# A change to a kernel

A Trainium2 kernel in raw Bass. Each change is traced through the code before it is run; then its result is given, and at the end why.

## The inputs

From the reference program:

~~~python
D_MODEL = 2048
BATCH = 1
SEQ = 256
DEPTH = 2
N_MEM = 256
MEM_HEADS = 4
MEM_HEAD_DIM = 128
MEM_WIDTH = MEM_HEADS * MEM_HEAD_DIM
MIX_WIDTH = D_MODEL
TOKEN_WIDTH = MIX_WIDTH - MEM_WIDTH
POOL_GROUPS = 4
POOL_WINDOWS = (2, 4, 8, 16)
POOL_GROUP_DIM = TOKEN_WIDTH // POOL_GROUPS
MLA_HEADS = 12
QK_NOPE_DIM = 128
QK_ROPE_DIM = 64
V_HEAD_DIM = 128
Q_LORA_RANK = 512
KV_LORA_RANK = 512
ROPE_THETA = 10000.0
Q_BLOCK = 128
MLA_SCALE = (QK_NOPE_DIM + QK_ROPE_DIM) ** -0.5
MLA_IN_WIDTH = Q_LORA_RANK + KV_LORA_RANK + QK_ROPE_DIM + MEM_WIDTH
MLA_OUT_WIDTH = MLA_HEADS * V_HEAD_DIM + MEM_WIDTH
D_FF = 5632
CONV_WIDTH = 3
N_POOL_LAYERS = (DEPTH + 1) // 2
N_MLA_LAYERS = DEPTH // 2
ALPHA = (2 * DEPTH) ** 0.25
BETA = (8 * DEPTH) ** -0.25
LN_EPS = 1e-5
RMS_EPS = 1e-6
kernel_name = "hybrid_pool_mla_memory_encoder"
~~~

The reference program's inputs, by name, type and shape:

~~~text
x: float32 [1, 256, 2048]
mem: float32 [1, 256, 2048]
positions: int32 [1, 256]
pool_w_in: float32 [1, 2048, 2048]
pool_group_w: float32 [1, 4, 384, 384]
pool_scale: float32 [1, 1536]
pool_w_out: float32 [1, 2048, 2048]
mla_w_in: float32 [1, 2048, 1600]
mla_q_norm_g: float32 [1, 512]
mla_kv_norm_g: float32 [1, 512]
mla_w_uq: float32 [1, 512, 2304]
mla_w_uk: float32 [1, 512, 1536]
mla_w_uv: float32 [1, 512, 1536]
mla_w_out: float32 [1, 2048, 2048]
mem_w_kv: float32 [2, 2048, 1024]
ln1_g: float32 [2, 2048]
ln1_b: float32 [2, 2048]
ln2_g: float32 [2, 2048]
ln2_b: float32 [2, 2048]
ffn_w_up: float32 [2, 2048, 11264]
ffn_conv_w: float32 [2, 3, 11264]
ffn_conv_b: float32 [2, 11264]
ffn_w_down: float32 [2, 5632, 2048]
~~~

## The kernel

This version passes the check below. Parts that the changes do not touch are left out, as marked.

~~~python
from contextlib import ExitStack
import concourse.bass as bass
from concourse import mybir
P = 128
F32 = mybir.dt.float32
F32R = mybir.dt.float32r
I32 = mybir.dt.int32
ALU = mybir.AluOpType
ACT = mybir.ActivationFunctionType
AX_X = mybir.AxisListType.X
RING = 4
UNIT = 1024
BANK = 512
HEAD = 128
ROPE = 64
WINDOWS = (2, 4, 8, 16)
PAD = 8
MAGIC = 1.5 * 2.0 ** 23
TWO_PI_PARTS = (6.28125, 1.9350051879882812e-03, 3.0199159819e-07)
class Steps:
    def __init__(self, engine, sem):
        self.engine, self.sem, self.n, self.turn = engine, sem, 0, 0
    def done(self, instruction):
        instruction.then_inc(self.sem, 1)
        self.n += 1
        return self.n
    def wait(self, n=None):
        self.engine.wait_ge(self.sem, (self.n if n is None else n) + self.turn)
    def loop(self, i, per_turn):
        self.first, self.per_turn = self.n, per_turn
        self.turn = i * per_turn
    def end_loop(self, turns):
        assert self.n - self.first == self.per_turn, (self.n - self.first, self.per_turn)
        self.turn = 0
        self.n = self.first + self.per_turn * turns
def encoder_trunk(nc, x, mem, positions, pool_w_in, pool_group_w, pool_scale, pool_w_out, mla_w_in,
                  mla_q_norm_g, mla_kv_norm_g, mla_w_uq, mla_w_uk, mla_w_uv, mla_w_out, mem_w_kv,
                  ln1_g, ln1_b, ln2_g, ln2_b, ffn_w_up, ffn_conv_w, ffn_conv_b, ffn_w_down, inv_freq, out):
    _, S, D = x.shape
    DEPTH = ffn_w_up.shape[0]
    FF = ffn_w_down.shape[1]
    KC = D // P
    FC = FF // P
    TB = S // P
    MEM_HEADS = mem_w_kv.shape[2] // (2 * HEAD)
    MLA_HEADS = mla_w_uk.shape[2] // HEAD
    QL = mla_w_uq.shape[1]
    LC = QL // P
    POOL_CH = D - MEM_HEADS * HEAD
    POOL_CHUNKS = POOL_CH // P
    GC = POOL_CHUNKS // len(WINDOWS)
    ALPHA = (2 * DEPTH) ** 0.25
    MEM_SCALE = HEAD ** -0.5
    MLA_SCALE = (HEAD + ROPE) ** -0.5
    assert (S, D, DEPTH, FC, MEM_HEADS, MLA_HEADS, LC) == (256, 2048, 2, 44, 4, 12, 4)
    UG = KC // 2
    DG = FC // 2
    FG = FC // 4
    U_IN0 = 2 * UG
    U_K = [0, U_IN0 + 4 * UG]
    U_GW = U_K[1] + UG
    U_OUT = [U_GW + 6, 0]
    U_V = [UG, U_OUT[0] + 4 * UG]
    U_UP = [U_V[1] + UG, 0]
    U_DOWN = [U_UP[0] + 2 * FG * UG, 0]
    U_IN1 = U_DOWN[0] + 4 * DG
    U_UQ = U_IN1 + 3 * UG + 2
    U_QR = U_UQ + 6
    U_UK = U_QR + 3
    U_UV = U_UK + 6
# ... lines 71 to 73 left out
    U_END = U_DOWN[1] + 4 * DG
    G_IN0, G_GW, G_OUT0 = 2, 7, 10
    G_K, G_V = [0, 6], [1, G_OUT0 + 4]
# ... lines 77 to 79 left out
    G_UQ = G_IN1 + 4
    G_QR = G_UQ + 3
    G_UK = G_QR + 2
    G_UV = G_UK + 3
    G_OUT1 = G_UV + 3
    G_OUT = [G_OUT0, G_OUT1]
    G_UP = [G_UP0, G_OUT1 + 4]
    G_DOWN = [G_DOWN0, G_OUT1 + 4 + 2 * FG]
    H_K, H_IN0 = [0, 5], 1
    H_GW = H_K[1] + 1
    H_OUT = [H_GW + 3, 0]
    H_UP = [H_OUT[0] + 3, 0]
    H_DOWN = [H_UP[0] + 2 * FG, 0]
    H_IN1 = H_DOWN[0] + 3
    H_UQ = H_IN1 + 4
    H_QR = H_UQ + 3
    H_UK = H_QR + 2
# ... lines 97 to 99 left out
    kv_scratch = nc.dram_tensor("kv_scratch", (P, 8 * S), F32, kind="Internal").ap()
    with ExitStack() as ctx:
        def sb(name, shape, dt=F32):
            return ctx.enter_context(nc.sbuf_tensor(name, shape, dt))
        def sem(name):
            return ctx.enter_context(nc.semaphore(name))
# ... lines 106 to 109 left out
        KB = 1024
# ... lines 111 to 114 left out
        XY = base0
        AR = XY + KC * 2 * S * 4
        TR = AR + FC * 2 * S * 4
        assert nc.sbuf_base == TR + 3088 * 4, (nc.sbuf_base, TR)
        def at(name, shape, offset, dt=F32):
            return nc.alloc_sbuf_tensor_at(name, shape, dt, offset=offset)
        xy = at("xy", [P, KC, 2 * S], XY, F32R)
        act_hl = at("act_hl", [P, FC, 2 * S], AR, F32R)
        first_half = [at(f"first_half{k}", [P, 4, S], o) for k, o in ((0, AR + 32 * KB), (1, XY), (2, AR), (3, XY))]
        squares = [at(f"squares{k}", [P, 4, S], o + 4 * KB) for k, o in ((0, AR + 32 * KB), (1, XY), (2, AR), (3, XY))]
        sum_d = [at(f"sum_d{k}", [P, 4, S], o + 8 * KB) for k, o in ((0, AR + 32 * KB), (1, XY), (2, AR), (3, XY))]
        sum_dd = [at(f"sum_dd{k}", [P, 4, S], o + 12 * KB) for k, o in ((0, AR + 32 * KB), (1, XY), (2, AR), (3, XY))]
        mem_hl = at("mem_hl", [P, KC, 2 * S], AR, F32R)
        mem_rows = at("mem_rows", [P, TB, D], AR + 32 * KB)
        kv_mem = [at(f"kv_mem{l}", [P, 2, 4 * S], o) for l, o in ((0, AR + 49 * KB), (1, AR + 57 * KB))]
        x_rows = at("x_rows", [P, TB, D], AR + 65 * KB)
        conv_rows = at("conv_rows", [FC * 2, DEPTH, 4, P], AR + 81 * KB)
        ln_rows = at("ln_rows", [P, P], AR + 85 * KB)
        misc_rows = at("misc_rows", [POOL_CHUNKS + 2 * LC, P], AR + 85 * KB + 512)
        pos_i = at("pos_i", [P, S], AR + 86 * KB, I32)
        angle = at("angle", [P, S], AR + 87 * KB)
        turns = at("turns", [P, S], TR + 8 * KB)
        q_mem = [at("q_mem0", [P, 4, S], AR + 32 * KB + 13056), at("q_mem1", [P, 4, S], AR + 74 * KB)]
        u_pad = at("u_pad", [P, POOL_CHUNKS, S + 2 * PAD], AR + 32 * KB)
        win = [at(f"win{k}", [P, GC, S + 2 * PAD], TR + KB + 3264 * k) for k in range(2)]
        y_pool = [at(f"y_pool{k}", [P, 4, S], AR + (32 + 4 * k) * KB) for k in range(2)]
        pooled = at("pooled", [P, POOL_CHUNKS, 2 * S], AR + 65 * KB, F32R)
# ... lines 142 to 145 left out
        k_rope = at("k_rope", [P, 1, S], AR + 24 * KB)
        k_swap = at("k_swap", [P, 1, S], AR + 25 * KB)
        q_rope = at("q_rope", [P, MLA_HEADS // 2, S], AR + 26 * KB)
        q_swap = at("q_swap", [P, MLA_HEADS // 2, S], AR + 32 * KB)
        q_nope = at("q_nope", [P, MLA_HEADS, S], AR + 38 * KB)
        k_nope = at("k_nope", [P, MLA_HEADS, S], AR + 50 * KB)
        v_mla = at("v_mla", [P, TB, MLA_HEADS * HEAD], AR + 62 * KB)
        kv_back = at("kv_back", [P, 2, 4 * S], AR + 78 * KB)
        out_rows = at("out_rows", [P, TB, D], AR)
        h_pad = at("h_pad", [P, 4, S + 2], TR)
        gate = at("gate", [P, 4, S], TR + 4128)
        val = at("val", [P, 4, S], TR + 4128 + 4 * KB)
        probs = [at(f"probs{k}", [P, TB, S], TR + KB + 2 * KB * k) for k in range(3)]
        probs_t = [at(f"probs_t{k}", [P, TB, S], TR + 7 * KB + 2 * KB * k) for k in range(2)]
        soft = at("soft", [P, 4, 2 * 16], TR + 11 * KB)
        shift, mean, var, std, rstd, mean_sq, fold_a = [at(n, [P, S], TR + KB * k) for k, n in enumerate(
            ["shift", "mean", "var", "std", "rstd", "mean_sq", "fold_a"])]
        fold_b = at("fold_b", [P, 2, S], TR + 7 * KB)
        conv_col = sb("conv_col", [P, DEPTH, 4, 2 * FC])
        ln_col = sb("ln_col", [P, 4, DEPTH, KC])
        misc_col = sb("misc_col", [P, POOL_CHUNKS + 2 * LC])
        ident = sb("ident", [P, P])
        ones = sb("ones", [P, P])
        cos_t = sb("cos_t", [P, 1, S])
        sin_t = sb("sin_t", [P, 1, S])
        sign = sb("sign", [P, 1])
# ... lines 172 to 176 left out
        ps = ctx.enter_context(nc.psum_tensor("ps", [P, 8, BANK], F32))
# ... lines 178 to 208 left out
        neg_max = sem("neg_max")
# ... lines 210 to 251 left out
        pool_step = sem("pool_step")
        block = ctx.enter_context(nc.Block())
        def bank_set(g):
            return (g % 2) * 4
        def first_cols(g, nb=4):
            return ps[:, bank_set(g):bank_set(g) + nb, 0:S]
        def second_cols(g, nb=4):
            return ps[:, bank_set(g):bank_set(g) + nb, S:2 * S]
        def stat_banks(k):
            b = bank_set(LN_AT[k][4]) + 2
            return b, b + 1
        def head_bank(l, kind, n):
            n = {"scores": n % 3, "turned": 3 + n % 3, "out": 6 + n % 2}[kind]
            return (n + 4 * (1 - l)) % 8
        def wide(t, n):
            return t.to_broadcast([P, n, S])
        LN_AT = [(0, 0, U_OUT[0], UG, G_OUT[0], H_OUT[0]), (0, 1, U_DOWN[0], DG, G_DOWN[0], H_DOWN[0]),
                 (1, 0, U_OUT[1], UG, G_OUT[1], H_OUT[1]), (1, 1, U_DOWN[1], DG, G_DOWN[1], H_DOWN[1])]
        OUT_TURN = POOL_CHUNKS // 2
        SINGLES = 4
        PIECES = [(c, 1) for c in range(SINGLES)] + [(c, 2) for c in range(SINGLES, KC, 2)]
        NP = len(PIECES)
        EARLY = 3
        U_NEXT = [U_V[1], U_IN1, U_UP[1], U_END]
        def pieces_in(j):
            return sum(c <= 2 * j + 1 for c, _ in PIECES)
        def splits_after(k, p):
            if k == 0:
                return min(U_NEXT[0] + RING + 2 + p, U_UP[0] + RING + 2)
            first_left = RING if p > 1 else RING - 1
            return U_NEXT[k] + max(first_left, min(PIECES[p][0] // 2, RING + 2 if k != 1 else KC))
        HEADS = [[("mem", h) for h in range(MEM_HEADS)],
                 [("mem", h) for h in range(MEM_HEADS)] + [("mla", h) for h in range(MLA_HEADS)]]
        HEAD0 = [0, MEM_HEADS]
        def y_chunk(l, n):
            kind, h = HEADS[l][n]
            return POOL_CHUNKS + h if kind == "mem" else h
        def n_loads(u):
            if U_QR <= u < U_QR + 3:
                return LC
            return 2 if U_GW <= u < U_GW + 6 or U_IN1 + 2 * UG <= u < U_IN1 + 2 * UG + 2 or U_UQ <= u < U_QR else 1
        def landed(u):
            return 16 * sum(n_loads(v) for v in range(u % RING, u + 1, RING))
        @block.sync
        def _(sp):
            def load(u, src, turn=0):
                s = u % RING
                if u >= RING:
                    sp.wait_ge(lo_ready, u - RING + 1 + turn)
                sp.dma_start(raw[:, s, :].rearrange("p (a b) -> p a b", a=2), src).then_inc(raw_landed[s], 16)
            def load_parts(u, parts):
                s = u % RING
                assert len(parts) == n_loads(u)
                sp.wait_ge(lo_ready, u - RING + 1)
                for cols, n, src in parts:
                    if cols is None:
                        dst = raw[:, s, :].rearrange("p (c w) -> p c w", c=8)[:, :, n * ROPE:(n + 1) * ROPE]
                    else:
                        dst = raw[:, s, cols].rearrange("p (a b) -> p a b", a=n)
                    sp.dma_start(dst, src).then_inc(raw_landed[s], 16)
            def rows(w):
                return w.rearrange("(c p) n -> p c n", p=P)
            def load_groups(u0, w, cols, n_units, first=0):
                for g, c in enumerate(cols):
                    for j in range(n_units):
                        r = 2 * ((j + first) % n_units)
                        load(u0 + g * n_units + j, rows(w)[:, r:r + 2, c:c + 512])
            def load_group_loop(u0, w, n_groups, n_units):
                with sp.Fori(0, n_groups // 2) as i:
                    for g in range(2):
                        for j in range(n_units):
                            load(u0 + g * n_units + j,
                                 rows(w)[:, 2 * j:2 * j + 2,
                                         bass.ds(i * 1024 + g * 512, 512)],
                                 i * (2 * n_units))
# ... lines 327 to 358 left out
            def load_ffn(l):
                with sp.Fori(0, FG) as i:
                    for h in range(2):
                        for j in range(UG):
                            load(U_UP[l] + h * UG + j,
                                 rows(ffn_w_up[l])[:, 2 * j:2 * j + 2, bass.ds(i * 512 + h * FF, 512)], i * (2 * UG))
                load_group_loop(U_DOWN[l], ffn_w_down[l], 4, DG)
# ... lines 366 to 410 left out
            def skip(n):
                state[0] = n
            return to, skip
        @block.scalar
        def _(act):
            step = Steps(act, act_step)
            def split(u, turn, turn16):
                s = u % RING
                act.wait_ge(raw_landed[s], landed(u) + turn16)
                if u >= RING:
                    act.wait_ge(units_done, u - RING + 1 + turn)
                act.activation(w_hi[:, s, :], raw[:, s, :], ACT.Copy).then_inc(hi_ready, 1)
            split_to, skip_to = walk(act, split)
            def half_out(e, g, dst, nb=4):
                split_to(e + RING)
                act.wait_ge(units_done, e)
                act.activation(dst, first_cols(g, nb), ACT.Copy).then_inc(halves, 1)
# ... lines 428 to 436 left out
            def memory_keys(l):
                half_out(U_K[l] + UG, G_K[l], kv_mem[l][:, 0, :].rearrange("p (a b) -> p a b", a=4))
# ... lines 439 to 443 left out
                act.activation(res[:, 2 * j:2 * j + 2, :], bank, ACT.Copy)
                act.activation(xy[:, 2 * j:2 * j + 2, 0:S], bank, ACT.Copy).then_inc(x_hi, 1)
            def attention(l):
                heads, h0 = HEADS[l], HEAD0[l]
                n = len(heads)
                for s in range(n + 3):
                    if s < n:
                        scale = MEM_SCALE if heads[s][0] == "mem" else MLA_SCALE
                        act.wait_ge(neg_max, h0 + s + 1)
                        if s >= 3:
                            act.wait_ge(probs_turned, h0 + s - 2)
                        for t in range(TB):
                            ins = act.activation(probs[s % 3][:, t, :], ps[:, head_bank(l, "scores", s), t * S:(t + 1) * S], ACT.Exp,
                                                 bias=soft[:, 1, 2 * s + t:2 * s + t + 1], scale=scale,
                                                 accum_out=soft[:, 2, 2 * s + t:2 * s + t + 1])
                        ins.then_inc(exps, 1)
                    if 2 <= s < n + 2:
                        h = s - 2
                        act.wait_ge(probs_turned, h0 + h + 1)
                        if h >= 2:
                            act.wait_ge(heads_out, h0 + h - 1)
                        act.activation(probs_t[h % 2][:].rearrange("p a b -> p (a b)"),
                                       ps[:, head_bank(l, "turned", h), :], ACT.Copy).then_inc(probs_t_ready, 1)
                    if s >= 3:
                        h = s - 3
                        act.wait_ge(heads_out, h0 + h + 1)
                        act.activation(xy[:, y_chunk(l, h), 0:S], ps[:, head_bank(l, "out", h), 0:S],
                                       ACT.Copy).then_inc(y_hi, 1)
            def layer_norm(k):
                l, which, u0, n_units, g0, _ = LN_AT[k]
                for g in range(3):
                    if g:
                        act.wait_ge(evacuated, g0 + g)
                    if g == 1:
                        split_to(u0 + 2 * n_units + 1)
                        act.wait_ge(stat_done, 3 * k + 1)
                        act.activation(shift[:], ps[:, stat_banks(k)[0], 0:S], ACT.Copy, scale=1.0 / 512) \
                            .then_inc(shift_ready, 1)
                    half_out(u0 + (g + 1) * n_units, g0 + g, first_half[k][:])
                    if g == 1:
                        for gg, dst in ((0, sum_dd[k]), (1, squares[k])):
                            split_to(u0 + 2 * n_units + RING + gg + 1)
                            act.wait_ge(shifted, 4 * k + gg + 1)
                            act.activation(dst[:], res[:, 4 * gg:4 * gg + 4, :], ACT.Square).then_inc(squared, 1)
                    if g == 2:
                        act.wait_ge(sq_used, 2 * k + 1)
                        act.wait_ge(evacuated, g0 + 3)
                        act.activation(squares[k][:], res[:, 8:12, :], ACT.Square).then_inc(squared, 1)
                step.wait()
                step.done(act.activation(sqrt_warm[:], eps[:], ACT.Sqrt))
                split_to(u0 + 4 * n_units + RING - 1)
                act.wait_ge(sq_used, 2 * k + 2)
                for h in range(2):
                    act.wait_ge(shifted, 4 * k + 3 + h)
                    act.activation(squares[k][:, 2 * h:2 * h + 2, :], res[:, 12 + 2 * h:14 + 2 * h, :],
                                   ACT.Square).then_inc(squared, 1)
                if k == 0:
                    split_to(U_NEXT[0] + RING + 1)
                act.wait_ge(var_ready, k + 1)
                act.activation(std[:], var[:], ACT.Sqrt, bias=eps[:, 0:1]).then_inc(std_ready, 1)
                if k == 0:
                    split_to(U_NEXT[0] + RING + 2)
                gain, bias = ln_col[:, 2 * which, l, :], ln_col[:, 2 * which + 1, l, :]
                def add_bias(p):
                    c = PIECES[p][0]
                    if k < 3:
                        act.wait_ge(x_ready, KC // 2 + NP * k + p + 1)
                    act.activation(res[:, c, :], res[:, c, :], ACT.Identity, bias=bias[:, c:c + 1]).then_inc(affine, 1)
                for p, (c0, n) in enumerate(PIECES):
                    if p == SINGLES and k < 3:
                        add_bias(p - 1)
                    act.wait_ge(normed, NP * k + p + 1)
                    if n == 2:
                        for c in range(c0, c0 + n):
                            ins = act.activation(res[:, c, :], res[:, c, :], ACT.Identity, scale=gain[:, c:c + 1],
                                                 bias=bias[:, c:c + 1])
                        ins.then_inc(affine, 1)
                        if k < 3:
                            act.wait_ge(affine, NP * k + p + 1)
                            act.activation(xy[:, c0:c0 + n, 0:S], res[:, c0:c0 + n, :], ACT.Copy).then_inc(x_hi, 1)
                    elif k == 3:
                        add_bias(p)
                    else:
                        act.activation(xy[:, c0, 0:S], res[:, c0, :], ACT.Identity, bias=bias[:, c0:c0 + 1]) \
                            .then_inc(x_hi, 1)
                        if p:
                            add_bias(p - 1)
                    split_to(splits_after(k, p))
            def ffn(l):
                u0 = U_UP[l]
                A = RING + 2
# ... lines 535 to 538 left out
                    def ahead(a, b):
                        for j in range(a, b):
                            split(u0 + j, i * (2 * UG), i * (2 * UG // RING * 16))
# ... lines 542 to 550 left out
                    ahead(2 * UG + RING, 2 * UG + A)
                    act.wait_ge(product, i + (FG * l + 1))
                    act.wait_ge(kv_saved, 16)
                    act.activation(act_hl[:, bass.ds(i * 4, 4), 0:S], val[:], ACT.Copy).then_inc(act_hi, 1)
                skip_to(u0 + A + 2 * FG * UG)
            half_out(U_IN0 + UG, G_IN0, q_mem[0][:])
            act.wait_ge(pads_ready, 1)
            for g in range(3):
                half_out(U_IN0 + (2 + g) * UG, G_IN0 + 1 + g, u_pad[:, 4 * g:4 * g + 4, PAD:PAD + S])
            for k in range(len(WINDOWS)):
                if k == 3:
                    memory_keys(1)
                split_to(min(U_K[1] + RING + 3 * k, U_GW + RING))
                act.wait_ge(pool_diff, k + 1)
                act.activation(pooled[:, GC * k:GC * k + GC, 0:S], u_pad[:, GC * k:GC * k + GC, PAD:PAD + S],
                               ACT.Copy).then_inc(pool_hi, 1)
            attention(0)
            for g in range(3):
                split_to(U_GW + 2 * (g + 1) + RING)
                act.wait_ge(units_done, U_GW + 2 * (g + 1))
                if g == 2:
                    act.wait_ge(pool_y_ready, 1)
                for b in range(4):
                    ins = act.activation(y_pool[g % 2][:, b, :], ps[:, bank_set(G_GW + g) + b, 0:S], ACT.Copy,
                                         scale=misc_col[:, 4 * g + b:4 * g + b + 1])
                ins.then_inc(halves, 1)
                act.wait_ge(evacuated, G_GW + g + 1)
                act.activation(xy[:, 4 * g:4 * g + 4, 0:S], y_pool[g % 2][:], ACT.Copy).then_inc(pool_y_hi, 1)
            layer_norm(0)
            act.wait_ge(evacuated, G_V[1] + 1)
            act.dma_start(kv_scratch, kv_mem[1][:].rearrange("p a b -> p (a b)")).then_inc(kv_saved, 16)
            ffn(0)
            layer_norm(1)
            def latent_norm(n, e, g, gains):
                if n:
                    act.wait_ge(latent_ready, n)
                half_out(e, g, latent[:])
                act.wait_ge(evacuated, g + 1)
                act.activation(latent_sq[:], latent[:], ACT.Square).then_inc(lat_sq, 1)
# ... lines 590 to 599 left out
            def swap_halves(g, src, dst, quarters=range(4)):
                act.wait_ge(evacuated, g + 1)
                for q in quarters:
                    r, w = 32 * (q ^ 1), 32 * q
                    ins = act.activation(dst[w:w + 32, :, :], src[r:r + 32, :, :], ACT.Copy)
                ins.then_inc(swapped, 1)
# ... lines 606 to 619 left out
            split_to(U_OUT[1] + RING)
            attention(1)
            layer_norm(2)
            ffn(1)
# ... lines 624 to 629 left out
        def _(dve):
            step = Steps(dve, dve_step)
            def split(u, turn, turn16):
                s = u % RING
                dve.wait_ge(hi_ready, u + 1 + turn)
                dve.tensor_tensor(w_lo[:, s, :], raw[:, s, :], w_hi[:, s, :], ALU.subtract).then_inc(lo_ready, 1)
            split_to, skip_to = walk(dve, split)
            def add_half(e, g, h, dst, nb=4):
                split_to(e + RING)
                dve.wait_ge(halves, h + 1)
                dve.tensor_tensor(dst, dst, second_cols(g, nb), ALU.add).then_inc(evacuated, 1)
            def rows_out(e, g, dst):
                split_to(e + RING)
                dve.wait_ge(units_done, e)
                b = bank_set(g)
                dve.tensor_copy(dst, ps[:, b:b + TB, :]).then_inc(evacuated, 1)
            for j in range(KC // 2):
                dve.wait_ge(mem_hi, j + 1)
# ... lines 648 to 672 left out
            def heads_of(t):
                return t.rearrange("p (a b) -> p a b", a=4)
            def memory_keys(l):
                add_half(U_K[l] + UG, G_K[l], H_K[l], heads_of(kv_mem[l][:, 0, :]))
            def memory_values(l):
                rows_out(U_V[l] + UG, G_V[l], kv_mem[l][:, 1, :].rearrange("p (a b) -> p a b", a=TB))
            memory_keys(0)
            memory_values(0)
            def x_lo(c, n, src):
                dve.tensor_tensor(xy[:, c:c + n, S:2 * S], src, xy[:, c:c + n, 0:S], ALU.subtract).then_inc(x_ready, 1)
# ... lines 683 to 692 left out
            def attention(l):
                heads, h0 = HEADS[l], HEAD0[l]
                n = len(heads)
                for s in range(n + 3):
                    if s < n:
                        scale = MEM_SCALE if heads[s][0] == "mem" else MLA_SCALE
                        c = slice(2 * s, 2 * s + TB)
                        dve.wait_ge(scores_ready, h0 + s + 1)
                        scores = ps[:, head_bank(l, "scores", s), :].rearrange("p (a b) -> p a b", a=TB)
                        step.done(dve.tensor_reduce(soft[:, 0, c], scores, AX_X, ALU.max))
                        step.wait()
                        dve.tensor_scalar(soft[:, 1, c], soft[:, 0, c], -scale, None, ALU.mult).then_inc(neg_max, 1)
                    if 1 <= s <= n:
                        c = slice(2 * (s - 1), 2 * (s - 1) + TB)
                        dve.wait_ge(exps, h0 + s)
                        step.done(dve.reciprocal(soft[:, 3, c], soft[:, 2, c]))
                        step.wait()
                        for t in range(TB):
                            i = 2 * (s - 1) + t
                            ins = dve.tensor_scalar(probs[(s - 1) % 3][:, t, :], probs[(s - 1) % 3][:, t, :],
                                                    soft[:, 3, i:i + 1], None, ALU.mult)
                        ins.then_inc(probs_ready, 1)
                    if s >= 3:
                        h = s - 3
                        dve.wait_ge(y_hi, h0 + h + 1)
                        y = xy[:, y_chunk(l, h), :]
                        dve.tensor_tensor(y[:, S:2 * S], ps[:, head_bank(l, "out", h), 0:S], y[:, 0:S], ALU.subtract) \
                            .then_inc(y_ready, 1)
            def layer_norm(k):
                l, which, u0, n_units, g0, h0 = LN_AT[k]
                def chunks(g):
                    return res[:, 4 * g:4 * g + 4, :]
# ... lines 725 to 823 left out
            def ffn(l):
                u0 = U_UP[l]
                A = RING + 2
# ... lines 827 to 829 left out
                def convolve(dst, chunk, between=lambda: None):
                    def col(t, b):
                        return conv_col[:, l, t, bass.ds(chunk + b, 1)]
                    done = [step.done(dve.tensor_scalar(dst[:, b, :], h_pad[:, b, 1:S + 1], col(1, b), col(3, b),
                                                        ALU.mult, ALU.add)) for b in range(4)]
                    for t in (0, 2):
                        between()
                        for b in range(4):
                            step.wait(done[b])
                            done[b] = step.done(dve.scalar_tensor_tensor(
                                out=dst[:, b, :], in0=h_pad[:, b, t:t + S], scalar=col(t, b), in1=dst[:, b, :],
                                op0=ALU.mult, op1=ALU.add))
# ... lines 842 to 844 left out
                    def ahead(n):
                        for j in range(at_[0], n):
                            split(u0 + j, i * (2 * UG), 0)
                        at_[0] = n
                    def hidden(half):
                        g = G_UP[l] + half
                        dve.wait_ge(halves, i * 2 + (H_UP[l] + half + 1))
                        dve.tensor_tensor(h_pad[:, :, 1:S + 1], h_pad[:, :, 1:S + 1], second_cols(g), ALU.add) \
                            .then_inc(evacuated, 1)
                        dve.wait_ge(evacuated, i * 2 + (g + 1))
# ... lines 855 to 865 left out
                    dve.tensor_tensor(val[:], val[:], gate[:], ALU.mult).then_inc(product, 1)
                    dve.wait_ge(act_hi, i + (FG * l + 1))
                    a = act_hl[:, bass.ds(i * 4, 4), :]
                    dve.tensor_tensor(a[:, :, S:2 * S], val[:], a[:, :, 0:S], ALU.subtract).then_inc(act_ready, 1)
                step.end_loop(FG)
                skip_to(u0 + A + 2 * FG * UG)
            add_half(U_IN0 + UG, G_IN0, H_IN0, q_mem[0][:])
            for g in range(3):
                add_half(U_IN0 + (2 + g) * UG, G_IN0 + 1 + g, H_IN0 + 1 + g, u_pad[:, 4 * g:4 * g + 4, PAD:PAD + S])
            for k in range(len(WINDOWS)):
                if k == 3:
                    memory_keys(1)
                split_to(min(U_K[1] + RING + 3 * k, U_GW + RING))
                u = u_pad[:, GC * k:GC * k + GC, PAD:PAD + S]
                dve.wait_ge(windowed, k + 1)
                dve.tensor_tensor(u, win[(k + 1) % 2][:, :, PAD:PAD + S], u, ALU.subtract).then_inc(pool_diff, 1)
                dve.wait_ge(pool_hi, k + 1)
                p = pooled[:, GC * k:GC * k + GC, :]
                dve.tensor_tensor(p[:, :, S:2 * S], u, p[:, :, 0:S], ALU.subtract).then_inc(pooled_ready, 1)
            attention(0)
            for g in range(3):
                split_to(U_GW + 2 * (g + 1) + RING)
                dve.wait_ge(halves, H_GW + g + 1)
                yp = y_pool[g % 2]
                for b in range(4):
                    ins = dve.scalar_tensor_tensor(out=yp[:, b, :], in0=ps[:, bank_set(G_GW + g) + b, S:2 * S],
                                                   scalar=misc_col[:, 4 * g + b:4 * g + b + 1], in1=yp[:, b, :],
                                                   op0=ALU.mult, op1=ALU.add)
                ins.then_inc(evacuated, 1)
                dve.wait_ge(pool_y_hi, g + 1)
                y = xy[:, 4 * g:4 * g + 4, :]
                dve.tensor_tensor(y[:, :, S:2 * S], yp[:], y[:, :, 0:S], ALU.subtract).then_inc(pool_y_ready, 1)
            layer_norm(0)
            memory_values(1)
            ffn(0)
            layer_norm(1)
            def latent_norm(n, e, g, h):
                add_half(e, g, h, latent[:])
                dve.wait_ge(lat_sq, n + 1)
                sq = latent_sq
                step.done(dve.tensor_tensor(sq[:, 0:2, :], sq[:, 0:2, :], sq[:, 2:4, :], ALU.add))
                step.wait()
# ... lines 908 to 921 left out
            def rotate(n, t, swap, width):
                dve.wait_ge(swapped, (1, 3)[n - 1])
                step.done(dve.tensor_tensor(t[:], t[:], cos_t[:].to_broadcast([P, width, S]), ALU.mult))
                step.done(dve.tensor_tensor(swap[:], swap[:], sin_t[:].to_broadcast([P, width, S]), ALU.mult))
                step.wait()
                dve.tensor_tensor(t[:], t[:], swap[:], ALU.add).then_inc(rope_ready, 1)
# ... lines 928 to 943 left out
            split_to(U_OUT[1] + RING)
            attention(1)
            layer_norm(2)
            ffn(1)
            layer_norm(3)
        @block.gpsimd
        def _(pool):
            step = Steps(pool, pool_step)
            step.done(pool.memset(ident[:], 0.0))
            step.wait()
            step.done(pool.affine_select(out=ident[:], in_=ident[:], compare_op=ALU.not_equal, fill=1.0, base=0,
                                         pattern=[[-1, P]], channel_multiplier=1))
            step.wait()
# ... lines 957 to 998 left out
        def _(pe):
            def multiply(u, g, rhs, chunks, nb=4, width=512, first=False, last=False, turn=0, narrow=False):
                s, b0 = u % RING, bank_set(g)
                pe.wait_ge(lo_ready, u + 1 + turn)
                for c in range(chunks):
                    x_hl = rhs(c)
                    end = last and c == chunks - 1
                    for b in range(nb):
# ... lines 1007 to 1009 left out
                        if narrow:
                            pe.matmul(bank[:, 0:S], hi, x_hl[:, 0:S], start=first and c == 0, stop=False)
                            pe.matmul(bank[:, 0:S], hi, x_hl[:, S:2 * S], start=False, stop=False)
                            ins = pe.matmul(bank[:, 0:S], lo, x_hl[:, 0:S], start=False, stop=end)
# ... lines 1014 to 1016 left out
                        else:
                            pe.matmul(bank, hi, x_hl, start=first and c == 0, stop=False)
                            ins = pe.matmul(bank[:, S:2 * S], lo, x_hl[:, 0:S], start=False, stop=False)
                ins.then_inc(units_done, 1)
            def multiply_rows(u, g, lhs, chunks, first=False, last=False):
                s, b0 = u % RING, bank_set(g)
                pe.wait_ge(lo_ready, u + 1)
                for c in range(chunks):
                    x_hl = lhs(c)
                    hi, lo = w_hi[:, s, c * 512:(c + 1) * 512], w_lo[:, s, c * 512:(c + 1) * 512]
                    for t in range(TB):
                        x_hi_, x_lo_ = x_hl[:, t * P:(t + 1) * P], x_hl[:, S + t * P:S + (t + 1) * P]
                        end = last and c == chunks - 1
                        pe.matmul(ps[:, b0 + t, :], x_hi_, hi, start=first and c == 0, stop=False)
                        pe.matmul(ps[:, b0 + t, :], x_lo_, hi, start=False, stop=False)
                        ins = pe.matmul(ps[:, b0 + t, :], x_hi_, lo, start=False, stop=end)
                ins.then_inc(units_done, 1)
            def banks_free(g, turn=0):
                pe.wait_ge(evacuated, g - 1 + turn)
            def xy_chunk(j):
                return lambda c: xy[:, 2 * j + c, :]
            def column_sums(bank, src):
                return pe.matmul(ps[:, bank, 0:S], ones[:], src, start=True, stop=True)
            pe.wait_ge(consts_ready, 1)
            for j in range(KC // 2):
                pe.wait_ge(mem_landed[j // 2], 16)
                for c in range(2):
                    for t in range(TB):
                        ins = pe.transpose(ps[:, j, c * S + t * P:c * S + (t + 1) * P],
                                           mem_rows[:, t, (2 * j + c) * P:(2 * j + c + 1) * P], ident[:])
                ins.then_inc(mem_turned, 1)
            def memory_group(u, g, kind):
                for j in range(UG):
                    pe.wait_ge(mem_ready, j + 1)
                    (multiply, multiply_rows)[kind](u + j, g, lambda c: mem_hl[:, 2 * j + c, :], 2,
                                                    first=j == 0, last=j == UG - 1)
            for kind in range(2):
                pe.wait_ge(mem_ready, 4 * (kind + 1))
# ... lines 1055 to 1057 left out
            for j in range(KC // 2):
                if j >= 4:
                    pe.wait_ge(x_ready, j - 3)
                for c in range(2):
                    for t in range(TB):
                        ins = pe.transpose(ps[:, j % 4, c * S + t * P:c * S + (t + 1) * P],
                                           x_rows[:, t, (2 * j + c) * P:(2 * j + c + 1) * P], ident[:])
                ins.then_inc(x_turned, 1)
            pe.wait_ge(params_landed, 16 * (4 * DEPTH + 7))
            for l in range(DEPTH):
                pe.wait_ge(x_ready, 5 + l)
                for t in range(4):
                    ins = pe.transpose(ps[:, l, t * 2 * FC:(t + 1) * 2 * FC], conv_rows[:, l, t, :],
                                       ident[0:2 * FC, 0:2 * FC])
                ins.then_inc(params_turned, 1)
            pe.wait_ge(x_ready, 7)
            n_misc = POOL_CHUNKS + 2 * LC
            pe.transpose(ps[:, 2, 0:P], ln_rows[:], ident[:])
            pe.transpose(ps[:, 2, P:P + n_misc], misc_rows[:], ident[0:n_misc, 0:n_misc]).then_inc(params_turned, 1)
            def attention(l):
                heads, h0 = HEADS[l], HEAD0[l]
                n = len(heads)
                kv = (kv_mem[0], kv_back)[l]
                for s in range(n + 3):
                    if s < n:
                        kind, h = heads[s]
                        if kind == "mla" and h == 0:
                            pe.wait_ge(rope_ready, 2)
                        if s >= 3:
                            pe.wait_ge(exps, h0 + s - 2)
                        q = q_mem[l][:, h, :] if kind == "mem" else q_nope[:, h, :]
                        k = kv[:, 0, h * S:(h + 1) * S] if kind == "mem" else k_nope[:, h, :]
                        for t in range(TB):
                            bank = ps[:, head_bank(l, "scores", s), t * S:(t + 1) * S]
                            rot = kind == "mla"
                            ins = pe.matmul(bank, q[:, t * P:(t + 1) * P], k, start=True, stop=not rot)
                            if rot:
                                r = ROPE * (h % 2)
                                ins = pe.matmul(bank, q_rope[r:r + ROPE, h // 2, t * P:(t + 1) * P],
                                                k_rope[r:r + ROPE, 0, :], start=False, stop=True)
                        ins.then_inc(scores_ready, 1)
                    if s == 2:
                        pe.wait_ge(evacuated, (G_GW, G_OUT[1])[l])
                    if 2 <= s < n + 2:
                        h = s - 2
                        pe.wait_ge(probs_ready, h0 + h + 1)
                        if h >= 3:
                            pe.wait_ge(probs_t_ready, h0 + h - 2)
                        for m in range(TB):
                            for t in range(TB):
                                ins = pe.transpose(ps[:, head_bank(l, "turned", h), m * S + t * P:m * S + (t + 1) * P],
                                                   probs[h % 3][:, t, m * P:(m + 1) * P], ident[:])
                        ins.then_inc(probs_turned, 1)
                    if s >= 3:
                        n_, (kind, h) = s - 3, heads[s - 3]
                        pe.wait_ge(probs_t_ready, h0 + n_ + 1)
                        if n_ >= 2:
                            pe.wait_ge(y_ready, h0 + n_ - 1)
                        for m in range(TB):
                            v = kv[:, 1, m * 512 + h * HEAD:m * 512 + (h + 1) * HEAD] if kind == "mem" \
                                else v_mla[:, m, h * HEAD:(h + 1) * HEAD]
                            ins = pe.matmul(ps[:, head_bank(l, "out", n_), 0:S], v, probs_t[n_ % 2][:, m, :],
                                            start=m == 0, stop=m == TB - 1)
                        ins.then_inc(heads_out, 1)
            def early_sums(k):
                b_d, b_dd = stat_banks(k)
                pe.wait_ge(sums_ready, 2 * k + 2)
                pe.matmul(ps[:, b_d, 0:S], ones[:], fold_a[:], start=True, stop=False)
                pe.matmul(ps[:, b_dd, 0:S], ones[:], sum_dd[k][:, 0, :], start=True, stop=False)
            def last_sums(k):
                for i, (bank, rows_) in enumerate(zip(stat_banks(k), ((sum_d[k], (0, 1)), (squares[k], (0, 2))))):
                    for h in range(2):
                        pe.wait_ge(tail_sum, 4 * k + 2 * i + h + 1)
                        ins = pe.matmul(ps[:, bank, 0:S], ones[:], rows_[0][:, rows_[1][h], :], start=False, stop=h == 1)
                    ins.then_inc(stat_done, 1)
            def mix_out(l):
                k = 2 * l
                n_heads = HEAD0[l] + len(HEADS[l])
                for g in range(4):
# ... lines 1137 to 1142 left out
                    for j in range(UG):
# ... lines 1144 to 1156 left out
                        if g == 3 and j == 4:
                            early_sums(k)
                        multiply(U_OUT[l] + g * UG + j, gg, lambda cc: xy[:, c + cc, :], 2, first=j == 0,
                                 last=j == UG - 1, narrow=g == 3)
                if l == 0:
                    g = G_V[1]
                    banks_free(g)
                    for j in range(UG):
                        if j == 1:
                            last_sums(0)
                        multiply_rows(U_V[1] + j, g, lambda c: mem_hl[:, 2 * j + c, :], 2, first=j == 0,
                                      last=j == UG - 1)
                else:
                    last_sums(k)
            def ffn(l):
                k = 2 * l + 1
                with pe.Fori(0, FG) as i:
                    for h in range(2):
# ... lines 1175 to 1178 left out
                        for j in range(UG):
                            if h == 0:
                                pe.wait_ge(x_ready, KC // 2 + NP * 2 * l + pieces_in(j))
                            multiply(U_UP[l] + h * UG + j, g, xy_chunk(j), 2, first=j == 0, last=j == UG - 1,
                                     turn=i * (2 * UG))
                flat = act_hl[:].rearrange("p a b -> p (a b)")
                loops = (DG - 6) // RING
                for g in range(4):
# ... lines 1187 to 1190 left out
                    for j in range(2):
                        pe.wait_ge(act_ready, FG * l + 1)
                        multiply(u + j, gg, lambda c: act_hl[:, 2 * j + c, :], 2, first=j == 0, narrow=g == 3)
                    pe.wait_ge(act_ready, FG * l + FG - 2)
                    with pe.Fori(0, loops) as i:
# ... lines 1196 to 1210 left out
            for g in range(4):
                banks_free(G_IN0 + g)
                for j in range(UG):
                    if g == 0:
                        pe.wait_ge(x_ready, j + 1)
                        if j == 0:
                            pe.wait_ge(x_ready, 8)
                    multiply(U_IN0 + g * UG + j, G_IN0 + g, xy_chunk(j), 2, first=j == 0, last=j == UG - 1)
            banks_free(G_K[1])
            memory_group(U_K[1], G_K[1], 0)
# ... lines 1221 to 1316 left out
LN_EPS = 1e-5
RMS_EPS = 1e-6
_INS = ["x", "mem", "positions", "pool_w_in", "pool_group_w", "pool_scale", "pool_w_out", "mla_w_in", "mla_q_norm_g",
        "mla_kv_norm_g", "mla_w_uq", "mla_w_uk", "mla_w_uv", "mla_w_out", "mem_w_kv", "ln1_g", "ln1_b", "ln2_g",
        "ln2_b", "ffn_w_up", "ffn_conv_w", "ffn_conv_b", "ffn_w_down"]
def kernel(**inputs):
# ... lines 1323 to 1328 left out
    for name in _INS:
        a = _np.ascontiguousarray(inputs[name])
        arrays[f"in_{name}_dram"] = a
        args.append(nc.dram_tensor(f"in_{name}_dram", a.shape, _mybir.dt.from_np(a.dtype), kind="ExternalInput").ap())
    half = ROPE // 2
    freqs = _np.float32(10000.0) ** (-_np.arange(0, ROPE, 2, dtype=_np.float32) / _np.float32(ROPE))
    arrays["rotary_freq"] = _np.ascontiguousarray(_np.tile(freqs, P // half).reshape(P, 1).astype(_np.float32))
    args.append(nc.dram_tensor("rotary_freq", (P, 1), _mybir.dt.float32, kind="ExternalInput").ap())
    shape = inputs["x"].shape
    args.append(nc.dram_tensor("out_0_dram", shape, _mybir.dt.float32, kind="ExternalOutput").ap())
# ... lines 1339 to 1342 left out
~~~

## The check

Each version is built for the chip and then run in the instruction-level simulator with its race detector on. The run must end, and the outputs must be finite and agree with the reference within bounds. A version can fail by a data race, a semaphore race, a deadlock, NaN or inf, wrong values, a read of memory that it has not written, or a refusal by the build. The simulator fills memory that was never written with NaN and refuses most reads of bytes that still belong to an earlier tile.

## Change 1, to the kernel above

~~~diff
--- before.py
+++ after.py
@@ -560,13 +560,13 @@
             for k in range(len(WINDOWS)):
                 if k == 3:
                     memory_keys(1)
+                    attention(0)
                 split_to(min(U_K[1] + RING + 3 * k, U_GW + RING))
                 act.wait_ge(pool_diff, k + 1)
                 act.activation(pooled[:, GC * k:GC * k + GC, 0:S], u_pad[:, GC * k:GC * k + GC, PAD:PAD + S],
                                ACT.Copy).then_inc(pool_hi, 1)
-            attention(0)
             for g in range(3):
-                split_to(U_GW + 2 * (g + 1) + RING)
+                split_to(U_GW + 2 * (g + 1) + RING - 1)
                 act.wait_ge(units_done, U_GW + 2 * (g + 1))
                 if g == 2:
                     act.wait_ge(pool_y_ready, 1)
@@ -574,6 +574,7 @@
                     ins = act.activation(y_pool[g % 2][:, b, :], ps[:, bank_set(G_GW + g) + b, 0:S], ACT.Copy,
                                          scale=misc_col[:, 4 * g + b:4 * g + b + 1])
                 ins.then_inc(halves, 1)
+                split_to(U_GW + 2 * (g + 1) + RING)
                 act.wait_ge(evacuated, G_GW + g + 1)
                 act.activation(xy[:, 4 * g:4 * g + 4, 0:S], y_pool[g % 2][:], ACT.Copy).then_inc(pool_y_hi, 1)
             layer_norm(0)
@@ -875,6 +876,7 @@
             for k in range(len(WINDOWS)):
                 if k == 3:
                     memory_keys(1)
+                    attention(0)
                 split_to(min(U_K[1] + RING + 3 * k, U_GW + RING))
                 u = u_pad[:, GC * k:GC * k + GC, PAD:PAD + S]
                 dve.wait_ge(windowed, k + 1)
@@ -882,9 +884,8 @@
                 dve.wait_ge(pool_hi, k + 1)
                 p = pooled[:, GC * k:GC * k + GC, :]
                 dve.tensor_tensor(p[:, :, S:2 * S], u, p[:, :, 0:S], ALU.subtract).then_inc(pooled_ready, 1)
-            attention(0)
             for g in range(3):
-                split_to(U_GW + 2 * (g + 1) + RING)
+                split_to(U_GW + 2 * (g + 1) + RING - 1)
                 dve.wait_ge(halves, H_GW + g + 1)
                 yp = y_pool[g % 2]
                 for b in range(4):
@@ -892,6 +893,7 @@
                                                    scalar=misc_col[:, 4 * g + b:4 * g + b + 1], in1=yp[:, b, :],
                                                    op0=ALU.mult, op1=ALU.add)
                 ins.then_inc(evacuated, 1)
+                split_to(U_GW + 2 * (g + 1) + RING)
                 dve.wait_ge(pool_y_hi, g + 1)
                 y = xy[:, 4 * g:4 * g + 4, :]
                 dve.tensor_tensor(y[:, :, S:2 * S], yp[:], y[:, :, 0:S], ALU.subtract).then_inc(pool_y_ready, 1)
~~~

### Trace

1. The hunks.
 - ACT pool loop: `attention(0)` moves from after the four windows to inside `k == 3`, behind `memory_keys(1)`. It touches `probs`, `probs_t`, `soft`, `neg_max`, `exps`, `y_hi`, and PSUM banks 4-7 and 0-3.
 - ACT group loop: `split_to` ends one unit earlier, and a second `split_to` follows the `halves` increment. It touches `w_hi`, `hi_ready`, `units_done`.
 - DVE pool loop: the same move of `attention(0)`. It touches `win`, `u_pad`, `windowed`, `pool_diff`, `pooled_ready`.
 - DVE group loop: the same two-part split, the second after the `evacuated` increment. It touches `w_lo`, `lo_ready`.

2. The constants are UG = 8, U_IN0 = 16, U_K[1] = 48, U_GW = 56, U_OUT[0] = 62, G_K[1] = 6 and G_GW = 7. `memory_keys(1)` splits to 60 on both engines, which covers all units of U_K[1]. The next `split_to(min(61, 60))` adds nothing.

3. Can PE serve attention this early? The printed PE wait at s = 2 is `evacuated >= G_GW` = 7, met by `add_half` of group 6, inside `memory_keys(1)` and ahead of the moved call on DVE. PE's order around line 1221 is left out. Its place can still be bounded: scores of layer 0 use banks 4, 5, 6, and group 7 uses banks 4-7. The old DVE evacuated group 7 only after attention. Had PE put group 7 before it, scores would have overwritten an unevacuated group or waited for it for ever. So the heads come before the group products on PE, and the printed lines show no cycle here. A left-out wait on `pooled_ready` before the heads cannot be excluded.

4. Group-loop splits, g = 0: first to 61, where unit 60 waits `units_done >= 57`. ACT then waits for 58, writes `y_pool[0]`, and splits unit 61, which needs 58. DVE adds, increments `evacuated`, then splits unit 61 after `hi_ready` 62, which ACT has issued before its `evacuated` wait. No circle arises. For g = 1 the units are 62 and 63, needing 59 and 60; for g = 2 they are 64 and 65, needing 61 and 62, and ACT waits for 62 itself. Order of units is kept on both engines, so slots match.

5. Which bytes does attention write? `probs[k]` lies at TR + 1024 + 2048k with TB·S·4 = 2048 bytes each: probs[0] is TR+1024..3072, probs[1] ..5120, probs[2] ..7168. `probs_t[0]` starts at TR+7168. `win[k]` lies at TR + 1024 + 3264k, each 3·272·4 = 3264 bytes: win[0] is TR+1024..4288, win[1] is TR+4288..7552. So probs[0] lies wholly inside win[0], and probs[1] crosses both.

6. Who still needs `win` then? At k = 3 DVE does `dve.wait_ge(windowed, k + 1)` and reads `win[(k + 1) % 2]` = win[0], giving `pool_diff` 4. Previously ACT waited for `pool_diff` 4 before attention, so the last read of win[0], and the GpSimd write behind `windowed` 4, preceded the first exp. After the move ACT has waited only for `pool_diff` 3, and DVE only for `windowed` 3. Neither the ACT wait `neg_max >= 1` nor its source, `scores_ready`, carries `windowed` 4 in the printed lines.

7. Does another line order the GpSimd window against `probs`? The exp at s = 0 waits for `neg_max` only; `s >= 3` adds `probs_turned`, from PE. GpSimd's window code is left out, but its result for window 16 must go into win[0], since DVE reads it there. Nothing printed makes ACT wait for that write, and GpSimd and ACT are separate engines with their own instruction streams, joined only by semaphores, as the Trainium skill's architecture page states. The exp into probs[0] and the GpSimd write of win[0] are thus unordered accesses to TR+1024..3072.

8. Even if GpSimd finished first, DVE's k = 3 subtraction comes after all four heads, when win[0] holds the probabilities of heads 0, 1 and 3. The pooled values for chunks 9-11 would then be wrong. If GpSimd wrote later, the softmax rows would be spoiled.

9. `y_pool` over `u_pad`: the write at g = 0 follows ACT's `pool_diff` 4 and PE's units 56-57; the new order removes no printed wait for these early chunks. This place shows no separate fault.

10. Ranking: the unordered overlap of `probs` with `win` arises at the first exp, ahead of any output comparison. Wrong values would follow even on a lucky schedule. A deadlock is possible only through a left-out PE wait. The forecast is a data race.

Verdict before the run: it fails with a data race (chance of passing: 3 in 100).

### Result

The version failed with a data race.

~~~text
RaceCondition: Single-core race (core 0)
WRITE(probs0_102) without proper synchronization with prior op READ(win0_81) which is Pool instruction #53, but this WRITE is only synchronized with Pool instructions through #50.
Prior Instruction I-5689 :  PL TensorTensor wait:S[pool_step]>=10 out=[dt.float32@win1_82_set+4:[[816, 128], [272, 3], [1, 264]]] in=[dt.float32@win0_81_set+2:[[816, 128], [272, 3], [1, 264]], dt.float32@win0_81_set+6:[[816, 128], [272, 3], [1, 264]]] op=AluOpType.add  update:S[pool_step]++1
Current Instruction I-1830 : ACT Activation wait:S[neg_max]>=1 out=[dt.float32@probs0_102_set:[[512, 128], [1, 256]], dt.float32@soft_107_set+64:[[128, 128], [1, 1]]] in=[dt.float32@ps_set+2048:[[4096, 128], [1, 256]], dt.float32@soft_107_set+32:[[128, 128], [1, 1]], 0.08838834764831845, 0] func=ActivationFunctionType.Exp 
~~~

## Trying a fix

Steps 6 and 7 found it: ACT's exp into `probs0`, waiting only `neg_max` 1, is synchronised through Pool #50, while Pool #53 still reads `win0` for `win1`. Attention must follow `pool_diff` 4 on ACT, and DVE must issue that subtraction first, or both wait for ever.

~~~diff
--- before.py
+++ after.py
@@ -561,7 +561,8 @@
                 if k == 3:
                     memory_keys(1)
-                    attention(0)
                 split_to(min(U_K[1] + RING + 3 * k, U_GW + RING))
                 act.wait_ge(pool_diff, k + 1)
+                if k == 3:
+                    attention(0)
                 act.activation(pooled[:, GC * k:GC * k + GC, 0:S], u_pad[:, GC * k:GC * k + GC, PAD:PAD + S],
                                ACT.Copy).then_inc(pool_hi, 1)
@@ -877,9 +878,10 @@
                 if k == 3:
                     memory_keys(1)
-                    attention(0)
                 split_to(min(U_K[1] + RING + 3 * k, U_GW + RING))
                 u = u_pad[:, GC * k:GC * k + GC, PAD:PAD + S]
                 dve.wait_ge(windowed, k + 1)
                 dve.tensor_tensor(u, win[(k + 1) % 2][:, :, PAD:PAD + S], u, ALU.subtract).then_inc(pool_diff, 1)
+                if k == 3:
+                    attention(0)
                 dve.wait_ge(pool_hi, k + 1)
                 p = pooled[:, GC * k:GC * k + GC, :]
~~~

`pool_diff` 4 follows `windowed` 4 and DVE's last read of `win[0]`, so every write of `probs` and `probs_t` comes after the windows. Attention still precedes the last `pooled` copy. A PE wait for `pooled_ready` 4 ahead of the heads would deadlock, but the failing run reached the first exp without that count. The later two-part splits keep unit order and ask for products already finished, so a second fault there is unlikely. Chance of passing: 90 in 100.

The patched version passed the check.

The run confirms the cure, in the simulator only; the patched version was not run on a chip. The order added is what the shared bytes need. It gives up the overlap of attention with the last window. "Attention must follow" is too strong: disjoint bytes would also do. "ask for products already finished" is false: unit 60's split waits for `units_done` 57 before ACT's wait for 58. No run tested the two-part splits alone.

## Why change 1 failed

Tensors placed by offset on shared bytes need an order between engines for each conflicting pair, an intermediate read included. Before the change, ACT's own `act.wait_ge(pool_diff, k + 1)` at k = 3 stood ahead of `attention(0)` and gave it.

A chip is exposed too: the architecture page of the Trainium skill says engines run in parallel and synchronise only through semaphores, and the code gives none here.

The trace in hindsight. Steps 5 and 6 decided it: the byte overlap, then `pool_diff` 3 in place of 4. Step 7 named the Pool write of `win[0]`; the reported pair is a Pool read of it, same cause.

Step 8, "If GpSimd wrote later, the softmax rows would be spoiled", and step 10, "Wrong values would follow even on a lucky schedule", are too sweeping. If all of Pool's window-16 work ran after the last reads of `probs` and `probs_t`, and, as is likely, built the window from `u_pad` anew, DVE's wait for `windowed` 4 would give right values. Step 8's "heads 0, 1 and 3" is false: head 3 overwrites head 0 in `probs[0]`, so after the four heads the bytes of `win[0]` hold head 3 and part of head 1.

Step 3 rested on left-out PE lines. The patched version also gives `pooled_ready` 4 only after attention, so its pass excludes a left-out wait for that count before the heads. The failing run excludes one for `pool_diff` 4 before the first scores: it reached the first exp, and DVE there gave that count only after attention. The two-part splits of step 4 passed as part of that version.

To carry over. When a phase is moved ahead of a wait, list what that wait protected in buffers placed by offset, and compare byte ranges with every engine still using them, including its intermediate reads.
